# Two-layer transformer with retention, differential and memory attention, and SwiGLU

A Trainium2 kernel in Tile, and a series of changes to it. Each change is traced through the code, then its result is given.

The kernel runs two layers over 512 tokens: retention in the first, differential attention in the second, each with attention over 256 memory rows, an output projection and a SwiGLU block. Weight chunks arrive by DMA in `wr` pages and are split by ScalarE and VectorE or GpSimd into high and low parts, `wh` and `wl`; `mm3` forms each product from three matmuls into PSUM banks. Activations, norms and softmax pieces live in tagged SBUF pages with a fixed number of slots per tag. The main code emits projections, while `Weave` interleaves generator streams for heads and norms by a modelled clock. The counters in `free` limit how many pages the streams hold, and the framework adds the semaphores from the tile accesses.

## The inputs

The reference program's inputs, by name, type and shape:

~~~text
x: float32 [1, 512, 1024]
mem: float32 [1, 256, 1024]
attn_norm_w: float32 [2, 1024]
w_in: float32 [2, 1024, 2560]
w_out: float32 [2, 1024, 1024]
mem_norm_w: float32 [1024]
w_mem_kv: float32 [2, 1024, 512]
mem_q_norm_w: float32 [2, 64]
mem_k_norm_w: float32 [2, 64]
ret_gn_w: float32 [1, 6, 128]
diff_q_norm_w: float32 [1, 64]
diff_k_norm_w: float32 [1, 64]
diff_lambda_q1: float32 [1, 64]
diff_lambda_k1: float32 [1, 64]
diff_lambda_q2: float32 [1, 64]
diff_lambda_k2: float32 [1, 64]
diff_subln_w: float32 [1, 128]
ffn_norm_w: float32 [2, 1024]
w_gate_up: float32 [2, 1024, 5632]
w_down: float32 [2, 2816, 1024]
~~~

## The kernel

This version passes the check below.

~~~python
import heapq
import math
from contextlib import ExitStack
import numpy as np
import concourse.bass as bass
import concourse.tile as tile
from concourse import mybir
from concourse._compat import with_exitstack
from concourse.masks import make_identity
F32 = mybir.dt.float32
F32R = mybir.dt.float32r
AF = mybir.ActivationFunctionType
ALU = mybir.AluOpType
AX = mybir.AxisListType
P = 128
D = 1024
T = 512
M = 256
KT = D // P
TT = T // P
DEPTH = 2
H = 6
HM = 4
DH = 64
MAIN = 768
FFN = 2816
NF = FFN // P
EPS = 1e-6
LAM_INIT = 0.8 - 0.6 * math.exp(-0.3)
SUBS = ((0, 8), (8, 16), (16, 22))
CW = 1024
C_ATT, C_FFN, C_MEM = 0, 16, 32
C_MQ, C_MK, C_GN, C_DQ, C_DK, C_SUB, C_LAM = 40, 42, 44, 50, 51, 52, 53
NPAR = C_LAM + 4 * DH
def in_blocks(layer):
    r = lambda a, n: list(range(a, a + n))
    if layer == 0:
        out = [("v1", r(1280, 256) + r(2304, 256)), ("v0", r(768, 512))]
        for p in range(3):
            out += [(f"q{p}", r(p * P, P)), (f"k{p}", r(384 + p * P, P))]
        out += [(f"g{h}", r(1536 + h * P, P)) for h in range(H)]
    else:
        q0, q1, q2 = [(f"qk{p}", r(p * 256, 256) + r(768 + p * 256, 256)) for p in range(3)]
        v0, v1, qc = ("v0", r(1536, 512)), ("v1", r(2048, 256)), ("qc", r(2304, 256))
        out = [q0, v0, qc, q1, q2, v1]
    return out
KV_AT = (2, 0)
def chunk_specs():
    specs = []
    r = lambda a, n: list(range(a, a + n))
    for l in range(DEPTH):
        for j, (name, cols) in enumerate(in_blocks(l)):
            if j == KV_AT[l]:
                for i in range(4):
                    specs.append((("kv", l, i), "w_mem_kv", l, i * 256, 2, r(0, 512)))
            n = len(cols) // P
            for i in range(n):
                specs.append((("in", l, name, i), "w_in", l, i * (D // n), KT // n, cols))
        for d in range(KT):
            specs.append((("out", l, d), "w_out", l, 0, KT, r(d * P, P)))
        for s, (f0, f1) in enumerate(SUBS):
            for f in range(f0, f1):
                for u in range(2):
                    specs.append((("gu", l, f, u), "w_gate_up", l, 0, KT, r(u * FFN + f * P, P)))
            for d in range(KT):
                specs.append((("down", l, s, d), "w_down", l, f0 * P, f1 - f0, r(d * P, P)))
    return specs
SPECS = chunk_specs()
INDEX = {s[0]: i for i, s in enumerate(SPECS)}
DELAY = {("pe", "act"): 0.20, ("pe", "dve"): 0.20, ("act", "pe"): 0.23, ("act", "dve"): 0.14,
         ("act", "pool"): 0.17, ("dve", "pe"): 0.20, ("dve", "act"): 0.13, ("dve", "pool"): 0.16,
         ("pool", "pe"): 0.20, ("pool", "dve"): 0.06, ("pool", "act"): 0.08}
EARLY = 0.3
def region(ap):
    step = ap.ap[0][0]
    lo = ap.offset % step
    return ap.tensor.name, lo, lo + 1 + sum(s * (n - 1) for s, n in ap.ap[1:])
def free_size(ap):
    n = 1
    for d in ap.shape[1:]:
        n *= d
    return n
class Weave:
    def __init__(self):
        self.n, self.q = 0, []
        self.clock = {"pe": 0.0, "dve": 0.0, "act": 0.0, "pool": 0.0, "dma": 0.0}
        self.written = {}
        self.floor = self.last = self.cur = 0.0
    @property
    def t(self):
        return self.clock["pe"]
    def add(self, gen, delay=0.0):
        heapq.heappush(self.q, (self.t + delay, self.n, gen))
        self.n += 1
    def run(self, engine, us, outs, ins):
        start = max(self.clock[engine], self.floor)
        for ap in ins + outs:
            name, lo, hi = region(ap)
            for a, b, end, by in self.written.get(name, ()):
                if a < hi and lo < b and by != engine:
                    start = max(start, end + DELAY.get((by, engine), 0.0))
        end = self.clock[engine] = start + us
        for ap in outs:
            name, lo, hi = region(ap)
            w = [z for z in self.written.get(name, ()) if z[0] < lo or z[1] > hi]
            self.written[name] = w + [(lo, hi, end, engine)]
        self.last = end
        self.cur = max(self.cur, end + 0.2)
    def backlog(self):
        return max(self.clock["dve"], self.clock["act"]) - self.t
    def step(self):
        due, _, gen = heapq.heappop(self.q)
        self.clock["pe"] = max(self.t, due - EARLY)
        self.cur = 0.0
        try:
            delay = next(gen)
        except StopIteration:
            return
        due = max(self.t, self.cur) if delay is None else self.t + delay
        heapq.heappush(self.q, (due, self.n, gen))
        self.n += 1
    def pump(self):
        while self.q and self.q[0][0] <= self.t + EARLY:
            self.step()
    def until(self, cond):
        for _ in range(100000):
            if cond():
                return
            self.step()
        raise RuntimeError("the side streams wait for each other")
class Engine:
    def __init__(self, weave, name, engine):
        self.weave, self.name, self.engine = weave, name, engine
    def __getattr__(self, op):
        call = getattr(self.engine, op)
        def go(out, *args, **kw):
            named = [v for k, v in kw.items() if isinstance(v, bass.AP) and k != "accum_out"]
            ins = [v for v in args if isinstance(v, bass.AP)] + named
            outs = [out] + [v for k, v in kw.items() if k == "accum_out"]
            n = free_size(ins[0] if op == "tensor_reduce" else out)
            if self.name == "pe":
                us = max(0.107, n * 0.000417) * (1 if ins[0].dtype == F32R or op == "transpose" else 4)
            elif self.name == "act":
                us = 0.09 + 0.00084 * n + 0.19 * ("accum_out" in kw)
            elif self.name == "pool":
                us = 0.3 + 0.165 * n if kw.get("op") == ALU.pow else 0.17 + 0.0021 * n
            elif self.name == "dma":
                us = n * P * 4 / 360e3
            else:
                us = 0.07 + 0.00104 * n + 0.06 * any(free_size(v) == 1 and n > 1 for v in ins[1:])
            self.weave.run(self.name, us, outs, ins)
            return call(out, *args, **kw)
        return go
@with_exitstack
def body(ctx: ExitStack, tc: tile.TileContext, x_d, mem_d, w_d, par_d, dec_d, ali_d, out_d):
    nc = tc.nc
    const = ctx.enter_context(tc.tile_pool(name="const", bufs=1))
    sb = ctx.enter_context(tc.tile_pool(name="sb", bufs=1))
    ps = ctx.enter_context(tc.tile_pool(name="ps", bufs=1, space=bass.MemoryType.PSUM))
    W = Weave()
    V, A, G = Engine(W, "dve", nc.vector), Engine(W, "act", nc.scalar), Engine(W, "pool", nc.gpsimd)
    TE, DMA = Engine(W, "pe", nc.tensor), Engine(W, "dma", nc.sync)
    uid = [0]
    def nm(s):
        uid[0] += 1
        return f"{s}_{uid[0]}"
    def page(tag, shape, bufs, dt=F32):
        return sb.tile(shape, dt, tag=tag, name=nm(tag), bufs=bufs)
    CAP = {"wk": 12, "qk": 16, "zo": 6, "tab": 3, "ps": 8, "acc": 4, "o": 2}
    free = dict(CAP)
    banks = [0.0] * CAP["ps"]
    def need(tag, n, also=None):
        W.until(lambda: free[tag] >= n and (also is None or free[also] >= n))
        for z in (tag, also) if also else (tag,):
            free[z] -= n
    def take(**tags):
        while any(free[tag] < n for tag, n in tags.items()):
            yield 0.5
        for tag, n in tags.items():
            free[tag] -= n
    def give(tag, n):
        free[tag] += n
        if tag == "ps":
            for _ in range(n):
                heapq.heappush(banks, W.last)
    def wk(shape, dt=F32):
        return page("wk", shape, CAP["wk"] + 1, dt)
    def qk(shape, dt=F32R):
        return page("qk", shape, CAP["qk"], dt)
    def zo(shape, dt=F32):
        return page("zo", shape, CAP["zo"], dt)
    def tab(shape):
        return page("tab", shape, 3)
    def small(n):
        return page("sm", [P, n], 24)
    def bank():
        b = ps.tile([P, 512], F32, tag="ps", name=nm("ps"), bufs=CAP["ps"])
        W.written[region(b[:, :])[0]] = [(0, 512, heapq.heappop(banks), "dve")]
        return b
    def acc():
        need("ps", 1, "acc")
        return bank()
    def f(ap):
        return ap.bitcast(F32)
    ident = const.tile([P, P], F32, name="ident")
    make_identity(nc, ident)
    ones = const.tile([P, P], F32, name="ones")
    nc.vector.memset(ones, 1.0)
    mhalf = const.tile([P, 16], F32, name="mhalf")
    nc.vector.memset(mhalf, -0.5)
    mvH = const.tile([P, 2, HM, P], F32R, name="mvH")
    mvL = const.tile([P, 2, HM, P], F32R, name="mvL")
    nc.gpsimd.memset(f(mvH), 0.0)
    nc.gpsimd.memset(f(mvL), 0.0)
    mkH = const.tile([P, 2, M], F32R, name="mkH")
    mkL = const.tile([P, 2, M], F32R, name="mkL")
    xT = [const.tile([P, T], F32, name=f"xT{k}") for k in range(KT)]
    par = const.tile([P, NPAR], F32, name="par")
    der = const.tile([P, 8], F32, name="der")
    def col(c):
        return par[:, c:c + 1]
    def mm3(out, a, b, start, stop):
        (aH, aL), (bH, bL) = a, b
        TE.matmul(out, lhsT=aH, rhs=bH, start=start, stop=False)
        TE.matmul(out, lhsT=aH, rhs=bL, start=False, stop=False)
        TE.matmul(out, lhsT=aL, rhs=bH, start=False, stop=stop)
    def transpose(out, src):
        TE.transpose(out, src, ident)
    def split_h(dH, src, scale=None):
        if scale is None:
            A.activation(dH, src, AF.Copy)
        else:
            A.activation(dH, src, AF.Copy, scale=scale)
    def split_l(dH, dL, src, scale=None):
        if scale is None:
            V.tensor_tensor(dL, src, f(dH), op=ALU.subtract)
        else:
            V.scalar_tensor_tensor(dL, src, scale, f(dH), op0=ALU.mult, op1=ALU.subtract)
    def split(dH, dL, src, scale=None):
        split_h(dH, src, scale)
        split_l(dH, dL, src, scale)
    def split_later(*parts):
        for dH, _, *src in parts:
            split_h(dH, *src)
        yield
        for p in parts:
            split_l(*p)
    def power(dst, src, n):
        G.tensor_tensor(dst, src, mhalf[:, :n], op=ALU.pow)
    loaded, staged = {}, {}
    def stage_load(i):
        if i in loaded or i >= len(SPECS):
            return
        n = SPECS[i][4] * len(SPECS[i][5])
        raw = page("wr", [P, CW], 3)
        parts = 2 if i < 4 else 1
        cuts = [slice(j * n // parts, (j + 1) * n // parts) for j in range(parts)]
        for s in cuts:
            DMA.dma_start(raw[:, s], w_d[i][:, s])
        loaded[i] = raw, cuts, n
    def stage(i):
        if i in staged or i >= len(SPECS):
            return
        stage_load(i)
        raw, cuts, n = loaded[i]
        W.floor = W.t
        wH = page("wh", [P, CW], 3, F32R)
        wL = page("wl", [P, CW], 3, F32R)
        for s in cuts:
            split_h(wH[:, s], raw[:, s])
            if SPECS[i][0][0] == "in" and SPECS[i][0][1] == 1:
                G.tensor_tensor(wL[:, s], raw[:, s], f(wH[:, s]), op=ALU.subtract)
            else:
                split_l(wH[:, s], wL[:, s], raw[:, s])
        W.floor = 0.0
        staged[i] = [t[:, :n].rearrange("p (k n) -> p k n", k=SPECS[i][4]) for t in (wH, wL)]
    def chunk(*key):
        i = INDEX[key]
        for j in range(3 if i > 3 else 1):
            stage(i + j)
        return staged.pop(i)
    def xw_page():
        return page("xw", [P, T], 2 * KT, F32R)
    def add_square(sq_sum, s, first):
        if first:
            A.activation(sq_sum, s, AF.Square)
        else:
            sq = tab([P, T])[:, :sq_sum.shape[1]]
            A.activation(sq, s, AF.Square)
            G.tensor_tensor(sq_sum, sq_sum, sq, op=ALU.add)
    def sum_squares(srcs, ntok):
        sq_sum = tab([P, T])[:, :ntok]
        for k, s in enumerate(srcs):
            add_square(sq_sum, s, k == 0)
        return sq_sum
    class Norm:
        pass
    def token_norm(srcs, ntok, out, bc=False, sq_sum=None):
        n = ntok // P
        if sq_sum is None:
            sq_sum = sum_squares(srcs, ntok)
        yield
        yield from take(ps=1)
        pr = bank()
        for t in range(n):
            TE.matmul(pr[:, t:t + 1], lhsT=sq_sum[:, t * P:(t + 1) * P], rhs=ones[:, 0:1], start=True, stop=True)
        m, e, r = [page("r", [P, TT], 8)[:, :n] for _ in range(3)]
        V.tensor_scalar(m, pr[:, :n], 1.0 / D, EPS, op0=ALU.mult, op1=ALU.add)
        V.tensor_scalar(e, m, EPS, None, op0=ALU.mult)
        power(r, m, n)
        give("ps", 1)
        out.m, out.em, out.r = m, e, r
        if bc:
            yield from take(wk=1)
            diag = wk([P, T])
            for t in range(TT):
                V.tensor_scalar(diag[:, t * P:(t + 1) * P], ident, r[:, t:t + 1], None, op0=ALU.mult)
            yield
            give("wk", 1)
            yield from take(ps=1)
            pb = bank()
            TE.matmul(pb, lhsT=ones, rhs=diag, start=True, stop=True)
            out.bc = tab([P, T])
            A.activation(out.bc, pb, AF.Copy)
            give("ps", 1)
    def norm_x(c, bc=False):
        xw = []
        for k in range(KT):
            h_, l_ = xw_page(), xw_page()
            split(h_, l_, xT[k], scale=col(c + k))
            xw.append((h_, l_))
        nrm = Norm()
        W.add(token_norm(xT, T, nrm, bc))
        W.pump()
        return xw, nrm
    def first_norm(c, nrm):
        xw, sq_sum = [], tab([P, T])
        def before(i):
            for k in (2 * i, 2 * i + 1):
                h_, l_ = xw_page(), xw_page()
                split(h_, l_, xT[k], scale=col(c + k))
                xw.append((h_, l_))
            for k in (2 * i, 2 * i + 1):
                add_square(sq_sum, xT[k], k == 0)
            if i == 3:
                W.add(token_norm(None, T, nrm, sq_sum=sq_sum))
        return xw, before
    def tok_block(layer, name, xw, evac, before=lambda i: None):
        accs = []
        for i in range(4):
            before(i)
            wH, wL = chunk("in", layer, name, i)
            for t in range(TT):
                ts = slice(t * P, (t + 1) * P)
                if i == 0:
                    accs.append(acc())
                for kk in range(2):
                    k = 2 * i + kk
                    mm3(accs[t], (xw[k][0][:, ts], xw[k][1][:, ts]), (wH[:, kk, :], wL[:, kk, :]), k == 0, k == KT - 1)
                if i == 3:
                    evac(t, accs[t])
                W.pump()
    def tok_block_half(layer, name, xw, evac):
        ws = [chunk("in", layer, name, i) for i in range(2)]
        for t in range(TT):
            a = acc()
            ts = slice(t * P, (t + 1) * P)
            for k in range(KT):
                w = ws[k // 4]
                mm3(a[:, :256], (xw[k][0][:, ts], xw[k][1][:, ts]), (w[0][:, k % 4, :], w[1][:, k % 4, :]), k == 0, k == KT - 1)
                if k == KT - 1:
                    evac(t, a[:, :256])
                if k % 4 == 3:
                    W.pump()
    def feat_tile(a, w, acts, first=True, last=True):
        for i, (k, act) in enumerate(acts):
            mm3(a, (w[0][:, k, :], w[1][:, k, :]), act, first and i == 0, last and i == len(acts) - 1)
            W.pump()
    def group_norm(src, em, groups, dst):
        n = groups * DH
        sq = wk([P, n])
        A.activation(sq, src, AF.Square)
        ms = small(groups)
        V.tensor_reduce(ms, sq.rearrange("p (g d) -> p g d", d=DH), axis=AX.X, op=ALU.add)
        mt, q = small(groups), small(groups)
        V.tensor_scalar(mt, ms, 1.0 / DH, em, op0=ALU.mult, op1=ALU.add)
        power(q, mt, groups)
        yield
        V.tensor_tensor(dst.rearrange("p (g d) -> p g d", d=DH), src.rearrange("p (g d) -> p g d", d=DH),
                                q.unsqueeze(2).to_broadcast([P, groups, DH]), op=ALU.mult)
    def head_norm(z, po, em):
        sq = wk([P, TT, P])
        A.activation(sq, po.rearrange("p (t e) -> p t e", t=TT), AF.Square)
        ms, mt, q = small(TT), small(TT), small(TT)
        V.tensor_reduce(ms, sq, axis=AX.X, op=ALU.add)
        V.scalar_tensor_tensor(mt, ms, 1.0 / P, em, op0=ALU.mult, op1=ALU.add)
        power(q, mt, TT)
        yield
        V.tensor_tensor(z, po.rearrange("p (t e) -> p t e", t=TT), q.unsqueeze(2).to_broadcast([P, TT, P]), op=ALU.mult)
    def mem_load(layer):
        if layer == 0:
            free["qk"] -= 8
            hs, ls = [[qk([P, 2, M]) for _ in range(4)] for _ in range(2)]
        else:
            hs, ls = [[page("v", [P, 3, M], 8, F32R) for _ in range(3)] for _ in range(2)]
        raws = [zo([P, 2, M]) for _ in range(4)]
        n = 2 if layer == 0 else 3
        wm = [(hs[k // n][:, k % n, :], ls[k // n][:, k % n, :]) for k in range(KT)]
        srcs = [raws[k // 2][:, k % 2, :] for k in range(KT)]
        def load(kp):
            DMA.dma_start(raws[kp], mem_d[kp])
        def prepare(kp):
            for k in (2 * kp, 2 * kp + 1):
                split(*wm[k], srcs[k], scale=col(C_MEM + k))
        return wm, srcs, load, prepare
    def mem_kv(layer, mem, before=lambda i: None):
        wm, srcs, load, prepare = mem
        need("ps", 2, "o")
        accs = [bank() for _ in range(2)]
        for i in range(4):
            before(i)
            wH, wL = chunk("kv", layer, i)
            for m in range(2):
                ms = slice(m * P, (m + 1) * P)
                for kk in range(2):
                    k = 2 * i + kk
                    mm3(accs[m], (wm[k][0][:, ms], wm[k][1][:, ms]), (wH[:, kk, :], wL[:, kk, :]), k == 0, k == KT - 1)
                    W.pump()
        if layer == 0:
            give("qk", 8)
        mem_norm = Norm()
        W.add(mem_side(layer, accs, srcs, mem_norm), 1.0)
        return mem_norm
    def mem_side(layer, accs, srcs, nrm):
        for m in range(2):
            for par_ in range(2):
                src = accs[m][:, 256:512].rearrange("p (a b d) -> p a b d", a=2, b=2)[:, :, par_, :]
                o = slice(par_ * DH, (par_ + 1) * DH)
                dH, dL = [z[:, m].rearrange("p (a b) d -> p a b d", b=2)[:, :, par_, o] for z in (mvH, mvL)]
                split(dH, dL, src)
        yield from token_norm(srcs, M, nrm)
        yield from take(wk=2)
        mkn = []
        for m in range(2):
            mkn.append(wk([P, 256]))
            yield from group_norm(accs[m][:, :256], nrm.em[:, m:m + 1], 4, mkn[m])
        give("ps", 2)
        give("o", 2)
        yield
        for m in range(2):
            yield from take(ps=1)
            pt = bank()
            for hp in range(2):
                transpose(pt[:, hp * P:(hp + 1) * P], mkn[m][:, hp * P:(hp + 1) * P])
            ms = slice(m * P, (m + 1) * P)
            split(mkH[:, :, ms], mkL[:, :, ms], pt[:, :256].rearrange("p (a b) -> p a b", a=2), scale=col(C_MK + layer))
            give("ps", 1)
            yield
        give("wk", 2)
        nrm.done = True
    def qc_evac(layer, t, a, nrm, qcs):
        while not hasattr(nrm, "r"):
            yield 1.0
        yield from take(wk=1)
        qn = wk([P, 256])
        yield from group_norm(a, nrm.em[:, t:t + 1], 4, qn)
        give("ps", 1)
        give("acc", 1)
        yield
        yield from take(ps=1)
        pt = bank()
        for hp in range(2):
            transpose(pt[:, hp * P:(hp + 1) * P], qn[:, hp * P:(hp + 1) * P])
        ts = slice(t * P, (t + 1) * P)
        yield from split_later((qcs[0][:, :, ts], qcs[1][:, :, ts], pt[:, :256].rearrange("p (a b) -> p a b", a=2),
                                der[:, layer:layer + 1]))
        give("wk", 1)
        give("ps", 1)
        qcs[2].append(t)
    def qc_pages():
        return page("qc", [P, 2, T], 2, F32R), page("qc", [P, 2, T], 2, F32R), []
    def mem_attention(qcs, mem_norm, opage, done, pages):
        while len(qcs[2]) < TT or not hasattr(mem_norm, "done"):
            yield 1.0
        yield
        for hp in range(2):
            yield from take(ps=1, o=1)
            po = bank()
            for par_ in range(2):
                rows = slice(par_ * DH, (par_ + 1) * DH)
                hm = 2 * hp + par_
                yield from take(wk=6)
                pts = [wk([P, 2, M]) for _ in range(2)]
                sums, rs = small(4), small(4)
                yield from take(ps=2)
                scs = [bank(), bank()]
                for t in range(TT):
                    mm3(scs[t // 2][:, t % 2 * M:(t % 2 + 1) * M], (qcs[0][rows, hp, t * P:(t + 1) * P], qcs[1][rows, hp, t * P:(t + 1) * P]),
                        (mkH[rows, hp, :], mkL[rows, hp, :]), True, True)
                for tp in range(2):
                    mn = small(2)
                    V.tensor_reduce(mn, scs[tp].rearrange("p (a m) -> p a m", a=2), axis=AX.X, op=ALU.min)
                    for u in range(2):
                        A.activation(pts[tp][:, u, :], scs[tp][:, u * M:(u + 1) * M], AF.Exp, bias=mn[:, u:u + 1],
                                     scale=-1.0, accum_out=sums[:, 2 * tp + u:2 * tp + u + 1])
                give("ps", 2)
                yield
                V.reciprocal(rs, sums)
                for t in range(TT):
                    p_ = pts[t // 2][:, t % 2, :]
                    V.tensor_scalar(p_, p_, rs[:, t:t + 1], None, op0=ALU.mult)
                yield
                parts = []
                for m in range(2):
                    yield from take(ps=1)
                    tb = bank()
                    for t in range(TT):
                        transpose(tb[:, t * P:(t + 1) * P], pts[t // 2][:, t % 2, m * P:(m + 1) * P])
                    pH, pL = wk([P, T], F32R), wk([P, T], F32R)
                    yield from split_later((pH, pL, tb, mem_norm.r[:, m:m + 1]))
                    give("ps", 1)
                    parts.append((pH, pL))
                    yield
                for m in range(2):
                    mm3(po, (mvH[:, m, hm, :], mvL[:, m, hm, :]), parts[m], par_ == 0 and m == 0, par_ == 1 and m == 1)
                give("wk", 6)
            yield from pages()
            oH, oL = opage(), opage()
            yield from split_later((oH, oL, po))
            give("ps", 1)
            give("o", 1)
            done.append((oH, oL))
    def transpose_head(z):
        tb = bank()
        for t in range(TT):
            transpose(tb[:, t * P:(t + 1) * P], z[:, t, :])
        return tb
    def retention_layer(layer, xw, nrm, mem, before):
        vt = [(page("v", [P, MAIN], 8, F32R), page("v", [P, MAIN], 8, F32R)) for _ in range(TT)]
        qcs = qc_pages()
        oT, om, sg = {}, [], {}
        r2 = page("r", [P, TT], 8)
        def evac_v1(t, a):
            split(vt[t][0][:, 512:], vt[t][1][:, 512:], a[:, :256])
            W.add(qc_evac(layer, t, a[:, 256:512], nrm, qcs))
        tok_block(layer, "v1", xw, evac_v1, before)
        for i in range(4):
            mem[2](i)
        def evac_v0(t, a):
            split(vt[t][0][:, :512], vt[t][1][:, :512], a)
            give("ps", 1)
            give("acc", 1)
        tok_block(layer, "v0", xw, evac_v0)
        mem_norm = mem_kv(layer, mem, mem[3])
        W.until(lambda: hasattr(nrm, "r"))
        V.tensor_tensor(r2, nrm.r, nrm.r, op=ALU.mult)
        diag = wk([P, T])
        for t in range(TT):
            V.tensor_scalar(diag[:, t * P:(t + 1) * P], ident, nrm.r[:, t:t + 1], None, op0=ALU.mult)
        need("ps", 1)
        pb = bank()
        TE.matmul(pb, lhsT=ones, rhs=diag, start=True, stop=True)
        give("ps", 1)
        need("tab", 1)
        rb = tab([P, T])
        A.activation(rb, pb, AF.Copy)
        pairs = set()
        def qk_proj(p):
            res = []
            for c in "qk":
                a = acc()
                feat_tile(a, chunk("in", layer, f"{c}{p}", 0), list(enumerate(xw)))
                W.until(lambda: free["qk"] >= 7)
                need("qk", 2)
                pairs.add(f"{c}{p}")
                h_, l_ = qk([P, T]), qk([P, T])
                split(h_, l_, a)
                give("ps", 1)
                give("acc", 1)
                res.append((h_, l_))
            return res
        def attend(h, qh, kh):
            rows = slice((h % 2) * DH, (h % 2 + 1) * DH)
            yield from take(tab=1, qk=5)
            dec = tab([P, T])
            DMA.dma_start(dec, dec_d[h])
            big = [(qk([P, T]), qk([P, T])) for _ in range(2)]
            mid = qk([P, 2, 2 * P])
            place = [(big[0][0], big[0][1]), (big[1][0][:, :3 * P], big[1][1][:, :3 * P]),
                     (mid[:, 0, :], mid[:, 1, :]), (big[1][0][:, 3 * P:], big[1][1][:, 3 * P:])]
            sds = []
            yield from take(wk=4)
            for t in range(TT):
                n = T - t * P
                yield from take(ps=1)
                sc = bank()
                js = slice(t * P, (t + 1) * P)
                mm3(sc[:, :n], (kh[0][rows, js], kh[1][rows, js]), (qh[0][rows, t * P:], qh[1][rows, t * P:]), True, True)
                sds.append(wk([P, T])[:, :n])
                V.scalar_tensor_tensor(sds[t], sc[:, :n], r2[:, t:t + 1], dec[:, :n], op0=ALU.mult, op1=ALU.mult)
                give("ps", 1)
                split_h(place[t][0], sds[t])
                if t:
                    split_l(*place[t - 1], sds[t - 1])
                if t == 1:
                    yield
            give("tab", 1)
            if h % 2:
                give("qk", 4)
            yield
            split_l(*place[3], sds[3])
            started[0] = h + 1
            give("wk", 4)
            yield
            yield from take(ps=1, wk=1)
            po = bank()
            es = slice(h * P, (h + 1) * P)
            for b in range(TT):
                mm3(po[:, b * P:], (vt[b][0][:, es], vt[b][1][:, es]), place[b], b == 0, b == TT - 1)
            oe = wk([P, T])
            A.activation(oe, po, AF.Copy)
            give("qk", 5)
            give("ps", 1)
            yield
            yield from take(ps=1, zo=1)
            po = bank()
            for t in range(TT):
                transpose(po[:, t * P:(t + 1) * P], oe[:, t * P:(t + 1) * P])
            give("wk", 1)
            z = zo([P, TT, P])
            yield from head_norm(z, po, nrm.em)
            give("ps", 1)
            yield
            while h not in sg:
                yield 1.0
            yield from out_pages()
            yield from take(ps=1)
            tb = transpose_head(z)
            y = sg[h]
            V.scalar_tensor_tensor(y, tb, col(C_GN + h), y, op0=ALU.mult, op1=ALU.mult)
            give("ps", 1)
            oH, oL = qk([P, T]), qk([P, T])
            yield from split_later((oH, oL, y))
            oT[h] = (oH, oL)
            give("zo", 1)
            give("wk", 1)
        started = [0]
        def out_pages():
            while free["qk"] < (2 if started[0] == H else 7 if "k2" in pairs else 11):
                yield 0.5
            yield from take(qk=2)
        def lane(p, qh, kh):
            for h in (2 * p, 2 * p + 1):
                while started[0] < h or W.backlog() > 4.0:
                    yield 0.5
                W.add(attend(h, qh, kh))
                yield 1.0
        W.add(mem_attention(qcs, mem_norm, lambda: qk([P, T]), om, out_pages))
        for p in range(3):
            qh, kh = qk_proj(p)
            W.add(lane(p, qh, kh), 2.0)
        for h in range(H):
            a = acc()
            feat_tile(a, chunk("in", layer, f"g{h}", 0), list(enumerate(xw)))
            W.until(lambda: free["wk"] >= 6)
            need("wk", 1)
            y = wk([P, T])
            V.tensor_tensor(y, a, rb, op=ALU.mult)
            give("ps", 1)
            give("acc", 1)
            A.activation(y, y, AF.Silu)
            sg[h] = y
        return oT, om
    def diff_layer(layer, xw, nrm, mem_norm):
        lam, subw, dqn = der[:, 2:3], der[:, 3:4], der[:, 4:5]
        vt = [(page("v", [P, MAIN], 8, F32R), page("v", [P, MAIN], 8, F32R)) for _ in range(TT)]
        qcs = qc_pages()
        oT, om = {}, []
        vready = [set(), set()]
        def evac_v0(t, a):
            W.until(lambda: hasattr(nrm, "r"))
            split(vt[t][0][:, :512], vt[t][1][:, :512], a, scale=nrm.r[:, t:t + 1])
            give("ps", 1)
            give("acc", 1)
            vready[0].add(t)
        def evac_v1(t, a):
            W.until(lambda: hasattr(nrm, "r"))
            split(vt[t][0][:, 512:], vt[t][1][:, 512:], a, scale=nrm.r[:, t:t + 1])
            give("ps", 1)
            give("acc", 1)
            vready[1].add(t)
        def evac_qk(res, t, a, ready):
            while not hasattr(nrm, "r"):
                yield 0.5
            yield from take(wk=1)
            n_ = wk([P, 512])
            yield from group_norm(a, nrm.em[:, t:t + 1], 8, n_)
            give("ps", 1)
            give("acc", 1)
            yield
            yield from take(ps=1)
            pt = bank()
            for i in range(4):
                transpose(pt[:, i * P:(i + 1) * P], n_[:, i * P:(i + 1) * P])
            ts = slice(t * P, (t + 1) * P)
            yield from split_later(*((res[i][0][:, ts], res[i][1][:, ts], pt[:, i * P:(i + 1) * P],
                                      dqn if i < 2 else col(C_DK)) for i in range(4)))
            give("wk", 1)
            give("ps", 1)
            ready.append(t)
        def qk_proj(p):
            res, ready = [], []
            def evac(t, a):
                if t == 0:
                    need("qk", 8)
                    res.extend((qk([P, T]), qk([P, T])) for _ in range(4))
                W.add(evac_qk(res, t, a, ready))
            tok_block(layer, f"qk{p}", xw, evac)
            W.add(lane(p, res, ready))
        def unit(h, a, qT, kT, st):
            n = (a + 1) * P
            u = a // 2
            ts = slice(a * P, (a + 1) * P)
            es = slice(h * P, (h + 1) * P)
            pages = st["pages"][u]
            if u == 0:
                pr = [pages[c][:, a * P:a * P + n] for c in range(2)]
            else:
                pr = [pages[2 * (a - 2) + c][:, :n] for c in range(2)]
            st["p"][a] = pr[0]
            mn, s1, rho = small(2), small(2), small(1)
            yield from take(ps=2)
            scs = []
            for c in range(2):
                rows = slice(c * DH, (c + 1) * DH)
                scs.append(bank())
                mm3(scs[c][:, :n], (qT[0][rows, ts], qT[1][rows, ts]), (kT[0][rows, :n], kT[1][rows, :n]), True, True)
            if a == TT - 1:
                give("qk", 4)
            for c in range(2):
                V.tensor_tensor_reduce(pr[c], scs[c][:, :n], st["ali"][:, T - n:], scale=1.0, scalar=3.0e38,
                                       op0=ALU.add, op1=ALU.min, accum_out=mn[:, c:c + 1])
                dst = st["s0"][:, a:a + 1] if c == 0 else s1[:, 0:1]
                A.activation(pr[c], pr[c], AF.Exp, bias=mn[:, c:c + 1], scale=-1.0, accum_out=dst)
            give("ps", 2)
            st["started"] = a + 1
            if a == TT - 1:
                give("tab", 1)
            yield
            V.reciprocal(s1[:, 1:2], s1[:, 0:1])
            V.scalar_tensor_tensor(rho, st["s0"][:, a:a + 1], lam, s1[:, 1:2], op0=ALU.mult, op1=ALU.mult)
            V.scalar_tensor_tensor(pr[0], pr[1], rho, pr[0], op0=ALU.mult, op1=ALU.add)
            st["done"].add(a)
            if a % 2 == 0:
                return
            yield
            while a - 1 not in st["done"]:
                yield 0.5
            yield from take(ps=u + 1)
            parts = []
            for i in range(u + 1):
                pt = bank()
                w = 0
                for b in (2 * i, 2 * i + 1):
                    for t in (a - 1, a):
                        if b <= t:
                            transpose(pt[:, w:w + P], st["p"][t][:, b * P:(b + 1) * P])
                            w += P
                parts.append((pt, w))
            parts = [(wk([P, T], F32R)[:, :w], wk([P, T], F32R)[:, :w], pt[:, :w]) for pt, w in parts]
            yield from split_later(*parts)
            give("ps", u + 1)
            yield
            while st["av"] != u or a not in vready[h // 4]:
                yield 0.5
            if u == 0:
                yield from take(ps=1, o=1)
                st["po"] = bank()
            st["av"] += 1
            po = st["po"]
            for b in range(a + 1):
                lo = P if b == a else 0
                w = b % 2 * 2 * P
                part = [z[:, w:w + 2 * P - lo] for z in parts[b // 2][:2]]
                mm3(po[:, (a - 1) * P + lo:(a + 1) * P], (vt[b][0][:, es], vt[b][1][:, es]), part, b == 0, b == a)
            give("wk", 2 * u + 2)
            if a < TT - 1:
                return
            yield from take(wk=1)
            oe = wk([P, T])
            A.activation(oe, po, AF.Copy)
            give("ps", 1)
            give("o", 1)
            yield
            yield from take(ps=1, zo=1, **({"qk": 2} if h < 4 else {}))
            po = bank()
            for t in range(TT):
                transpose(po[:, t * P:(t + 1) * P], oe[:, t * P:(t + 1) * P])
            give("wk", 1)
            es0 = small(TT)
            V.scalar_tensor_tensor(es0, st["s0"], EPS, st["s0"], op0=ALU.mult, op1=ALU.mult)
            z = zo([P, TT, P])
            yield from head_norm(z, po, es0)
            give("ps", 1)
            yield
            yield from take(ps=1)
            tb = transpose_head(z)
            o = qk if h < 4 else lambda s: xw_page()
            oH, oL = o([P, T]), o([P, T])
            yield from split_later((oH, oL, tb, subw))
            give("ps", 1)
            oT[h] = (oH, oL)
            give("zo", 1)
        lanes = []
        def lane(p, res, ready):
            while len(ready) < TT or len(lanes) < p:
                yield 1.0
            yield
            for i in range(2):
                yield from take(tab=1)
                st = {"ali": tab([P, T]), "s0": page("s0", [P, TT], 4), "av": 0, "started": 0, "p": {}, "done": set(),
                      "pages": [[], []]}
                DMA.dma_start(st["ali"], ali_d[2 * p + i])
                for a in range(TT):
                    while free["wk"] < 6 + 2 * (a // 2) or st["started"] < a or W.backlog() > 4.0:
                        yield 0.5
                    if a != 1:
                        yield from take(wk=2)
                        st["pages"][a // 2] += [wk([P, T]) for _ in range(2)]
                    W.add(unit(2 * p + i, a, res[i], res[2 + i], st))
                    yield 0.5
            lanes.append(p)
        W.add(mem_attention(qcs, mem_norm, lambda: zo([P, T], F32R), om, lambda: take(zo=2)))
        for name, _ in in_blocks(layer):
            if name == "v0":
                tok_block(layer, name, xw, evac_v0)
            elif name == "v1":
                tok_block_half(layer, name, xw, evac_v1)
            elif name == "qc":
                tok_block_half(layer, name, xw, lambda t, a: W.add(qc_evac(layer, t, a, nrm, qcs)))
            else:
                qk_proj(int(name[2]))
        return oT, om
    def add_x(d, a, last):
        V.tensor_tensor(xT[d], a, xT[d], op=ALU.add)
        give("ps", 1)
        give("acc", 1)
        if last:
            DMA.dma_start(out_d[d], xT[d])
    def out_proj(layer, oT, om, early):
        late = [h for h in range(H) if h not in early]
        def acts(heads):
            W.until(lambda: all(h in oT for h in heads))
            return [(h, oT[h]) for h in heads]
        def mems():
            W.until(lambda: len(om) == 2)
            return [(H + i, om[i]) for i in range(2)]
        ws, accs = [], []
        for d in range(3):
            ws.append(chunk("out", layer, d))
            accs.append(acc())
            feat_tile(accs[d], ws[d], acts(early) + mems(), True, False)
        for d in range(3):
            feat_tile(accs[d], ws[d], acts(late), False, True)
            add_x(d, accs[d], False)
        for d in range(3, KT):
            w = chunk("out", layer, d)
            a = acc()
            feat_tile(a, w, acts(early) + mems() + acts(late))
            add_x(d, a, False)
        free.update(CAP)
    def swiglu(accs, rb):
        gu = [wk([P, T]), wk([P, T])]
        for u in range(2):
            V.tensor_tensor(gu[u], accs[u], rb, op=ALU.mult)
            give("ps", 1)
            give("acc", 1)
        A.activation(gu[0], gu[0], AF.Silu)
        G.tensor_tensor(gu[1], gu[0], gu[1], op=ALU.mult)
        yH, yL = qk([P, T]), qk([P, T])
        split(yH, yL, gu[1])
        return yH, yL
    def ffn(layer):
        xw, nrm = norm_x(C_FFN + 8 * layer, True)
        for s, (f0, f1) in enumerate(SUBS):
            ys, pending = [], []
            for f_ in range(f0, f1):
                accs = [acc(), acc()]
                for u in range(2):
                    feat_tile(accs[u], chunk("gu", layer, f_, u), list(enumerate(xw)))
                pending.append(accs)
                if not hasattr(nrm, "bc") and len(pending) < 2:
                    continue
                W.until(lambda: hasattr(nrm, "bc"))
                ys += [swiglu(accs, nrm.bc) for accs in pending]
                pending = []
            for d in range(KT):
                a = acc()
                feat_tile(a, chunk("down", layer, s, d), list(enumerate(ys)))
                add_x(d, a, layer == DEPTH - 1 and s == len(SUBS) - 1)
    warm = small(1)
    A.activation(warm, ones[:, 0:1], AF.Exp)
    nc.scalar.dma_start(par, par_d)
    need("ps", 1)
    pw = bank()
    for _ in range(10):
        TE.matmul(pw[:, :P], lhsT=ones, rhs=ones, start=True, stop=True)
    give("ps", 1)
    for i in range(4):
        for k in (2 * i, 2 * i + 1):
            DMA.dma_start(xT[k], x_d[k])
        if i < 3:
            stage_load(i)
    prod = wk([P, 2 * DH])
    lsum, lexp = small(2), small(2)
    lv = par[:, C_LAM:].rearrange("p (a b d) -> p a b d", a=2, b=2)
    V.tensor_tensor(prod.rearrange("p (a d) -> p a d", a=2), lv[:, :, 0, :], lv[:, :, 1, :], op=ALU.mult)
    V.tensor_reduce(lsum, prod.rearrange("p (a d) -> p a d", a=2), axis=AX.X, op=ALU.add)
    A.activation(lexp, lsum, AF.Exp)
    V.tensor_scalar(der[:, 0:2], par[:, C_MQ:C_MQ + 2], -(DH ** -0.5), None, op0=ALU.mult)
    V.tensor_tensor(der[:, 2:3], lexp[:, 1:2], lexp[:, 0:1], op=ALU.subtract)
    V.tensor_scalar(der[:, 2:3], der[:, 2:3], -LAM_INIT, None, op0=ALU.add)
    V.tensor_scalar(der[:, 3:4], col(C_SUB), 1.0 - LAM_INIT, None, op0=ALU.mult)
    V.tensor_scalar(der[:, 4:5], col(C_DQ), -(DH ** -0.5), None, op0=ALU.mult)
    nrm = Norm()
    xw, before = first_norm(C_ATT, nrm)
    out_proj(0, *retention_layer(0, xw, nrm, mem_load(0), before), [0, 1, 2, 3])
    ffn(0)
    mem1 = mem_load(1)
    for i in range(4):
        mem1[2](i)
        mem1[3](i)
    mem_norm = mem_kv(1, mem1)
    xw, nrm = norm_x(C_ATT + 8)
    out_proj(1, *diff_layer(1, xw, nrm, mem_norm), [0, 1, 2, 3])
    ffn(1)
def tables():
    p = np.arange(P)[:, None]
    c = np.arange(T)[None, :]
    dec = np.zeros((H, P, T), np.float32)
    ali = np.zeros((H, P, T), np.float32)
    for h in range(H):
        g = np.log(1.0 - 2.0 ** (-5.0 - h))
        d = np.exp(g * np.abs(c - p)) * 0.125
        dec[h] = np.where((p >= 64) & (c < 64), 0.0, d).astype(np.float32)
        slope = np.float32(2.0 ** (-8.0 * (h + 1) / H))
        b = slope * np.abs(p + 384 - c).astype(np.float32)
        ali[h] = np.where((p < 64) & (c >= 448), np.float32(1.0e38), b)
    return dec, ali
def lay_out(inp):
    x = np.ascontiguousarray(inp["x"][0].T).reshape(KT, P, T)
    mem = np.ascontiguousarray(inp["mem"][0].T.reshape(4, 2, P, M).transpose(0, 2, 1, 3))
    w = np.zeros((len(SPECS), P, CW), np.float32)
    for i, (_, name, l, row, kk, cols) in enumerate(SPECS):
        a = inp[name][l][row:row + kk * P][:, cols]
        n = a.shape[1]
        w[i, :, :kk * n] = a.reshape(kk, P, n).transpose(1, 0, 2).reshape(P, kk * n)
    par = np.zeros((P, NPAR), np.float32)
    for l in range(DEPTH):
        par[:, C_ATT + 8 * l:C_ATT + 8 * l + 8] = inp["attn_norm_w"][l].reshape(KT, P).T
        par[:, C_FFN + 8 * l:C_FFN + 8 * l + 8] = inp["ffn_norm_w"][l].reshape(KT, P).T
        par[:, C_MQ + l] = np.tile(inp["mem_q_norm_w"][l], 2)
        par[:, C_MK + l] = np.tile(inp["mem_k_norm_w"][l], 2)
    par[:, C_MEM:C_MEM + 8] = inp["mem_norm_w"].reshape(KT, P).T
    par[:, C_GN:C_GN + H] = inp["ret_gn_w"][0].T
    par[:, C_DQ] = np.tile(inp["diff_q_norm_w"][0], 2)
    par[:, C_DK] = np.tile(inp["diff_k_norm_w"][0], 2)
    par[:, C_SUB] = inp["diff_subln_w"][0]
    lam = [inp[f"diff_lambda_{n}"][0] for n in ("q1", "k1", "q2", "k2")]
    par[:, C_LAM:] = np.broadcast_to(np.concatenate(lam)[None], (P, 4 * DH))
    return x, mem, w, par
def kernel(**inputs):
    import concourse.bacc as _bacc
    from concourse.bass_utils import run_bass_kernel_spmd as _run
    inp = {k: np.asarray(v) for k, v in inputs.items()}
    arrays = dict(zip(("x_t", "mem_t", "w_t", "par_t"), lay_out(inp)))
    arrays["dec_t"], arrays["ali_t"] = tables()
    nc = _bacc.Bacc("TRN2", target_bir_lowering=False, num_devices=1)
    aps = [nc.dram_tensor(k, a.shape, F32, kind="ExternalInput").ap() for k, a in arrays.items()]
    out = nc.dram_tensor("out_t", (KT, P, T), F32, kind="ExternalOutput").ap()
    with tile.TileContext(nc) as tc:
        body(tc, *aps, out)
    r = _run(nc, [arrays], core_ids=[0])
    y = np.asarray(r.results[0]["out_t"]).reshape(D, T)
    return np.ascontiguousarray(y.T).reshape(1, T, D)
~~~

## The check

Each version is built for the chip and then run in the instruction-level simulator with its race detector on. The run must end, and the outputs must be finite and agree with the reference within bounds. A version can fail by a data race (a PSUM bank conflict among them), a semaphore race, a deadlock, NaN or inf, wrong values, a read of memory that it has not written, or a refusal by the build. The simulator fills memory that was never written with NaN and refuses most reads of bytes that still belong to an earlier tile. Tile gives a tile its slot at its first write; tiles of one tag take their slots in the order in which the code first writes them, while other ready work may be reordered; a deadlock over slots is found when the kernel is built.

## Change 1, to the kernel above

~~~diff
--- before.py
+++ after.py
@@ -192,7 +192,7 @@
     def tab(shape):
         return page("tab", shape, 3)
     def small(n):
-        return page("sm", [P, n], 24)
+        return page("sm", [P, n], 34)
     def bank():
         b = ps.tile([P, 512], F32, tag="ps", name=nm("ps"), bufs=CAP["ps"])
         W.written[region(b[:, :])[0]] = [(0, 512, heapq.heappop(banks), "dve")]
@@ -274,10 +274,13 @@
                 split_l(wH[:, s], wL[:, s], raw[:, s])
         W.floor = 0.0
         staged[i] = [t[:, :n].rearrange("p (k n) -> p k n", k=SPECS[i][4]) for t in (wH, wL)]
-    def chunk(*key):
+    def chunk(*key, ahead=2):
         i = INDEX[key]
-        for j in range(3 if i > 3 else 1):
+        for j in range(ahead + 1 if i > 3 else 1):
             stage(i + j)
+        top = max(staged)
+        for j in range(top + 1, top + 3):
+            stage_load(j)
         return staged.pop(i)
     def xw_page():
         return page("xw", [P, T], 2 * KT, F32R)
@@ -295,15 +298,19 @@
         return sq_sum
     class Norm:
         pass
-    def token_norm(srcs, ntok, out, bc=False, sq_sum=None):
+    def token_norm(srcs, ntok, out, bc=False, sq_sum=None, after=lambda: None):
         n = ntok // P
         if sq_sum is None:
+            yield from take(tab=2)
             sq_sum = sum_squares(srcs, ntok)
+        give("tab", 1)
+        after()
         yield
         yield from take(ps=1)
         pr = bank()
         for t in range(n):
             TE.matmul(pr[:, t:t + 1], lhsT=sq_sum[:, t * P:(t + 1) * P], rhs=ones[:, 0:1], start=True, stop=True)
+        give("tab", 1)
         m, e, r = [page("r", [P, TT], 8)[:, :n] for _ in range(3)]
         V.tensor_scalar(m, pr[:, :n], 1.0 / D, EPS, op0=ALU.mult, op1=ALU.add)
         V.tensor_scalar(e, m, EPS, None, op0=ALU.mult)
@@ -316,10 +323,10 @@
             for t in range(TT):
                 V.tensor_scalar(diag[:, t * P:(t + 1) * P], ident, r[:, t:t + 1], None, op0=ALU.mult)
             yield
-            give("wk", 1)
-            yield from take(ps=1)
+            yield from take(ps=1, tab=1)
             pb = bank()
             TE.matmul(pb, lhsT=ones, rhs=diag, start=True, stop=True)
+            give("wk", 1)
             out.bc = tab([P, T])
             A.activation(out.bc, pb, AF.Copy)
             give("ps", 1)
@@ -335,6 +342,7 @@
         return xw, nrm
     def first_norm(c, nrm):
         xw, sq_sum = [], tab([P, T])
+        free["tab"] -= 2
         def before(i):
             for k in (2 * i, 2 * i + 1):
                 h_, l_ = xw_page(), xw_page()
@@ -361,7 +369,7 @@
                     evac(t, accs[t])
                 W.pump()
     def tok_block_half(layer, name, xw, evac):
-        ws = [chunk("in", layer, name, i) for i in range(2)]
+        ws = [chunk("in", layer, name, i, ahead=2 - i) for i in range(2)]
         for t in range(TT):
             a = acc()
             ts = slice(t * P, (t + 1) * P)
@@ -404,6 +412,7 @@
         else:
             hs, ls = [[page("v", [P, 3, M], 8, F32R) for _ in range(3)] for _ in range(2)]
         raws = [zo([P, 2, M]) for _ in range(4)]
+        free["zo"] -= 4
         n = 2 if layer == 0 else 3
         wm = [(hs[k // n][:, k % n, :], ls[k // n][:, k % n, :]) for k in range(KT)]
         srcs = [raws[k // 2][:, k % 2, :] for k in range(KT)]
@@ -438,7 +447,7 @@
                 o = slice(par_ * DH, (par_ + 1) * DH)
                 dH, dL = [z[:, m].rearrange("p (a b) d -> p a b d", b=2)[:, :, par_, o] for z in (mvH, mvL)]
                 split(dH, dL, src)
-        yield from token_norm(srcs, M, nrm)
+        yield from token_norm(srcs, M, nrm, after=lambda: give("zo", 4))
         yield from take(wk=2)
         mkn = []
         for m in range(2):
@@ -584,6 +593,7 @@
             yield from take(tab=1, qk=5)
             dec = tab([P, T])
             DMA.dma_start(dec, dec_d[h])
+            yield 3.0
             big = [(qk([P, T]), qk([P, T])) for _ in range(2)]
             mid = qk([P, 2, 2 * P])
             place = [(big[0][0], big[0][1]), (big[1][0][:, :3 * P], big[1][1][:, :3 * P]),
@@ -803,6 +813,8 @@
             yield from head_norm(z, po, es0)
             give("ps", 1)
             yield
+            while h >= 4 and not projected:
+                yield 0.5
             yield from take(ps=1)
             tb = transpose_head(z)
             o = qk if h < 4 else lambda s: xw_page()
@@ -811,19 +823,21 @@
             give("ps", 1)
             oT[h] = (oH, oL)
             give("zo", 1)
-        lanes = []
+        lanes, projected = [], []
         def lane(p, res, ready):
             while len(ready) < TT or len(lanes) < p:
                 yield 1.0
             yield
             for i in range(2):
                 yield from take(tab=1)
-                st = {"ali": tab([P, T]), "s0": page("s0", [P, TT], 4), "av": 0, "started": 0, "p": {}, "done": set(),
+                st = {"ali": tab([P, T]), "s0": page("s0", [P, TT], 6), "av": 0, "started": 0, "p": {}, "done": set(),
                       "pages": [[], []]}
                 DMA.dma_start(st["ali"], ali_d[2 * p + i])
                 for a in range(TT):
                     while free["wk"] < 6 + 2 * (a // 2) or st["started"] < a or W.backlog() > 4.0:
                         yield 0.5
+                    if a == 0 and i == 0:
+                        yield 3.0
                     if a != 1:
                         yield from take(wk=2)
                         st["pages"][a // 2] += [wk([P, T]) for _ in range(2)]
@@ -840,6 +854,7 @@
                 tok_block_half(layer, name, xw, lambda t, a: W.add(qc_evac(layer, t, a, nrm, qcs)))
             else:
                 qk_proj(int(name[2]))
+        projected.append(True)
         return oT, om
     def add_x(d, a, last):
         V.tensor_tensor(xT[d], a, xT[d], op=ALU.add)
@@ -857,12 +872,13 @@
             return [(H + i, om[i]) for i in range(2)]
         ws, accs = [], []
         for d in range(3):
-            ws.append(chunk("out", layer, d))
+            ws.append(chunk("out", layer, d, ahead=2 - d))
             accs.append(acc())
             feat_tile(accs[d], ws[d], acts(early) + mems(), True, False)
         for d in range(3):
             feat_tile(accs[d], ws[d], acts(late), False, True)
             add_x(d, accs[d], False)
+            stage(INDEX["out", layer, d] + 3)
         for d in range(3, KT):
             w = chunk("out", layer, d)
             a = acc()
@@ -978,7 +994,7 @@
     nc = _bacc.Bacc("TRN2", target_bir_lowering=False, num_devices=1)
     aps = [nc.dram_tensor(k, a.shape, F32, kind="ExternalInput").ap() for k, a in arrays.items()]
     out = nc.dram_tensor("out_t", (KT, P, T), F32, kind="ExternalOutput").ap()
-    with tile.TileContext(nc) as tc:
+    with tile.TileContext(nc) as tc, tc.manual_schedule():
         body(tc, *aps, out)
     r = _run(nc, [arrays], core_ids=[0])
     y = np.asarray(r.results[0]["out_t"]).reshape(D, T)
~~~

The change builds the kernel under `tc.manual_schedule()`, counts `tab` and `zo` pages more fully, prefetches `wr` loads, limits staging with `ahead`, adds waits, and enlarges `sm` and `s0`. Two things are to be checked: whether each `wh`/`wl` page staged by `chunk` and `out_proj` takes a slot whose last matmul is already emitted, and whether the `tab`, `zo` and `wk` counts cover every live page.

With `ahead=2`, `chunk` writes page `i + 2` after all matmuls on chunk `i - 1` are emitted, so `i` to `i + 2` fill three slots. `tok_block_half` uses `ahead` 2, then 1: its two chunks and the next one. `out_proj` uses 2, 1, 0, and `stage(INDEX["out", layer, d] + 3)` follows the late matmuls of `d`, whose slot it takes. After a call, at most two `wr` pages from `top + 1` onward await a split.

`token_norm` takes two `tab` pages and returns them after the sum and after its matmuls; `out.bc` is counted, and `first_norm` subtracts two. `mem_load` subtracts four `zo` pages, which `after()` returns behind `sum_squares`, their last reader. In `unit`, two or four split pages inherit the `wk` count of score pages already transposed. A norm's uncounted `sq` lives within one step, in the thirteenth slot. The uncounted `diag` of `retention_layer` meets four `qc_evac` pages, two of `mem_side` and one `sq`: 8 of 13. `swiglu`'s two live with no stream beside them. Six `s0` slots serve six heads, and heads 4 and 5 write `xw` pages after `projected` is set, behind the last projection matmuls that read `xw`. Each slot wait traced here points to earlier instructions.

Verdict: it passes the check.

Result: the version passed the check.

## Change 2, to the kernel above

~~~diff
--- before.py
+++ after.py
@@ -98,7 +98,7 @@
             name, lo, hi = region(ap)
             for a, b, end, by in self.written.get(name, ()):
                 if a < hi and lo < b and by != engine:
-                    start = max(start, end + DELAY.get((by, engine), 0.0))
+                    start = max(start, end + DELAY.get((by, engine), 2.0))
         end = self.clock[engine] = start + us
         for ap in outs:
             name, lo, hi = region(ap)
@@ -139,7 +139,7 @@
             outs = [out] + [v for k, v in kw.items() if k == "accum_out"]
             n = free_size(ins[0] if op == "tensor_reduce" else out)
             if self.name == "pe":
-                us = max(0.107, n * 0.000417) * (1 if ins[0].dtype == F32R or op == "transpose" else 4)
+                us = max(0.107, n * 0.000417 * (1 if op == "transpose" or kw["rhs"].dtype == F32R else 4))
             elif self.name == "act":
                 us = 0.09 + 0.00084 * n + 0.19 * ("accum_out" in kw)
             elif self.name == "pool":
@@ -148,6 +148,8 @@
                 us = n * P * 4 / 360e3
             else:
                 us = 0.07 + 0.00104 * n + 0.06 * any(free_size(v) == 1 and n > 1 for v in ins[1:])
+            if self.name == "dma":
+                self.weave.clock["dma"] = max(self.weave.clock["dma"], self.weave.t)
             self.weave.run(self.name, us, outs, ins)
             return call(out, *args, **kw)
         return go
@@ -192,7 +194,7 @@
     def tab(shape):
         return page("tab", shape, 3)
     def small(n):
-        return page("sm", [P, n], 24)
+        return page("sm", [P, n], 32)
     def bank():
         b = ps.tile([P, 512], F32, tag="ps", name=nm("ps"), bufs=CAP["ps"])
         W.written[region(b[:, :])[0]] = [(0, 512, heapq.heappop(banks), "dve")]
~~~

The change alters the `Weave` cost model, with a default delay of 2.0, a new matmul cost and a DMA clock tied to the PE clock, and gives `sm` 32 slots. Two things are to be checked: whether the uncounted `tab` pages of `token_norm` and `first_norm` still get slots in the new emission order, and whether 32 `sm` and four `s0` slots admit every first write without a cycle.

`first_norm` keeps two `tab` pages live, `sq_sum` and one square, and `W.until(lambda: hasattr(nrm, "r"))` puts the matmuls on that sum before `rb`. `mem_side` sums in one step, so `rb`, its sum and a square make three. Seven Pool adds of 0.71 us delay that sum's matmul by 5 us; the first `dec` follows two projections of 24 × 0.21 us plus 2.0, and a second waits for `started[0]`. In layer 1 two sums and a square make three, and `ali` follows `nrm.r`.

Across a yield `sm` holds one `q` per norm (four under `acc`, six under `zo`, one in `mem_side`), at most eight `s1`, and `sums`: 20. One step adds three: 23 of 32.

A head starts at `free["wk"] >= 6`, and an unfinished one holds 6, 4 or 1. A fifth `s0` needs four heads at `oe`. Each then wants one bank, one `zo` (two remain beside `mem_attention`'s four) and two `qk` (eight remain beside pair 2's), while the new head wants two banks. The oldest reaches `es0` first, and the one slot that it releases is enough.

Verdict: it passes the check.

Result: the version passed the check.

## Change 3, on top of change 1

~~~diff
--- before.py
+++ after.py
@@ -98,7 +98,7 @@
             name, lo, hi = region(ap)
             for a, b, end, by in self.written.get(name, ()):
                 if a < hi and lo < b and by != engine:
-                    start = max(start, end + DELAY.get((by, engine), 0.0))
+                    start = max(start, end + DELAY.get((by, engine), 2.0))
         end = self.clock[engine] = start + us
         for ap in outs:
             name, lo, hi = region(ap)
@@ -148,6 +148,8 @@
                 us = n * P * 4 / 360e3
             else:
                 us = 0.07 + 0.00104 * n + 0.06 * any(free_size(v) == 1 and n > 1 for v in ins[1:])
+            if self.name == "dma":
+                self.weave.clock["dma"] = max(self.weave.clock["dma"], self.weave.t)
             self.weave.run(self.name, us, outs, ins)
             return call(out, *args, **kw)
         return go
@@ -192,7 +194,7 @@
     def tab(shape):
         return page("tab", shape, 3)
     def small(n):
-        return page("sm", [P, n], 34)
+        return page("sm", [P, n], 48)
     def bank():
         b = ps.tile([P, 512], F32, tag="ps", name=nm("ps"), bufs=CAP["ps"])
         W.written[region(b[:, :])[0]] = [(0, 512, heapq.heappop(banks), "dve")]
~~~

The change gives unlisted engine pairs a default delay of 2.0, holds the modelled DMA clock at or above the PE clock, and raises `sm` from 34 to 48 slots. Two things are to be checked: whether 48 `sm` slots hold all tiles live at once in the new fixed emission order, and whether the uncounted `wk` pages, such as `diag` in `retention_layer`, fit the one spare slot.

`small(groups)` with `groups` 8 is the largest `sm` tile: 32 bytes per partition, so 48 slots take 1.5 KiB. The other tags of `sb` are `wk` 13 × 2 = 26 KiB, `qk` 32, `zo` 12, `tab` 6, `wr`, `wh` and `wl` 12 each, `xw` 32, `v` 24 and `qc` 8, together 176. `r` and `s0` tiles of 16 bytes are padded to 32, so 8 and 6 slots add 0.25 and 0.1875. The pool asks for 177.9375 KiB.

`const` holds `ident` and `ones` 1 KiB, `mhalf` 64 bytes, `mvH` and `mvL` 8 KiB, `mkH` and `mkL` 4, `xT` 16, `par` 309 floats padded to 1248 bytes, and `der` 32 bytes: 30.3125 KiB. The sum is 208.25 KiB. The Trainium skill's page "SBUF — State Buffer" gives 224 KiB less a 16 KiB descriptor scratch, 208. With 34 slots the version it starts from needs 207.8125.

The `diag` page and the new clock have no part in this. `sb` finds no room, so no `sm` or `wk` slot is handed out and the build cannot go on.

Verdict: the build refuses it.

Result: the version was refused by the build.

~~~text
ValueError: Not enough space for pool "sb" with 177.9375 kb per partition, max_allocated=0 in MemoryType.SB. There was 177.53125 kb per partition left
  Pool allocated at kernel.py:160
  line 1000, in kernel: body(tc, *aps, out)
~~~

## Change 4, on top of change 1

~~~diff
--- before.py
+++ after.py
@@ -98,7 +98,7 @@
             name, lo, hi = region(ap)
             for a, b, end, by in self.written.get(name, ()):
                 if a < hi and lo < b and by != engine:
-                    start = max(start, end + DELAY.get((by, engine), 0.0))
+                    start = max(start, end + DELAY.get((by, engine), 2.0))
         end = self.clock[engine] = start + us
         for ap in outs:
             name, lo, hi = region(ap)
@@ -148,6 +148,8 @@
                 us = n * P * 4 / 360e3
             else:
                 us = 0.07 + 0.00104 * n + 0.06 * any(free_size(v) == 1 and n > 1 for v in ins[1:])
+            if self.name == "dma":
+                self.weave.clock["dma"] = max(self.weave.clock["dma"], self.weave.t)
             self.weave.run(self.name, us, outs, ins)
             return call(out, *args, **kw)
         return go
@@ -369,7 +371,7 @@
                     evac(t, accs[t])
                 W.pump()
     def tok_block_half(layer, name, xw, evac):
-        ws = [chunk("in", layer, name, i, ahead=2 - i) for i in range(2)]
+        ws = [chunk("in", layer, name, i) for i in range(2)]
         for t in range(TT):
             a = acc()
             ts = slice(t * P, (t + 1) * P)
~~~

The change raises the default modelled delay to 2.0, ties the DMA clock to the PE clock, and lets both `chunk` calls in `tok_block_half` stage two chunks ahead. Two things are to be checked: whether the fourth `wh`/`wl` page staged there gets a slot without waiting on matmuls emitted later in the manual order, and whether 34 `sm` slots suffice for the new emission order.

Layer 1 meets `tok_block_half` first at `qc`. The call for its piece 0 leaves `qc` 0, `qc` 1 and `qk1` 0 in the three `wh` slots. The call for piece 1 now runs with `ahead=2` too, so `split_h` writes a fourth page, for `qk1` 1, before the `for t` loop. Every `t` reads `ws[0]`, whose slot is freed only after `t = 3`, `k = 3`.

`tc.manual_schedule()` keeps each engine's emitted order, so ACT stops at that `split_h`. On PE, `W.pump()` after `t = 0` starts `qc_evac`; its `Square` stands behind the split on ACT, and its `qn` feeds transposes on PE. By the modelled costs, counted from an idle ACT and Pool, `qn` is ready at 7.1 us and `t = 2` ends at 3 × 24 × 0.107 = 7.7 us, so the transposes precede `t = 3`; the `unit` streams of `lane` put more ACT-fed transposes between the same matmuls. PE waits for ACT, ACT for the slot, and the slot for PE. The three `wr` pages, the held piece's and the next two, stay full and stop the loads as well.

The held split reads only `raw`, so the 34 `sm` slots have no part in the circle.

Verdict: it deadlocks.

Result: the version deadlocked.

~~~text
DeadlockException: Deadlock detected!
Tile wh_1093_5333 (needed by I-5335, InstActivation from kernel.py::154) is waiting for a slot of tag 'wh' of pool 'sb' (bufs=3); all of that tag's slots are held by wh_1044_5128, wh_1056_5189, wh_1090_5327.
Tile wr_1143_5564 (needed by I-5565, InstDMACopy from kernel.py::154) is waiting for a slot of tag 'wr' of pool 'sb' (bufs=3); all of that tag's slots are held by wr_1058_5193, wr_1092_5331, wr_1095_5337.
If the tiles on a line above must be live at the same time, raise bufs= for their tag or give some of them another tag.
  line 999, in kernel: with tile.TileContext(nc) as tc, tc.manual_schedule():
~~~

## Change 5, on top of change 1

~~~diff
--- before.py
+++ after.py
@@ -98,7 +98,7 @@
             name, lo, hi = region(ap)
             for a, b, end, by in self.written.get(name, ()):
                 if a < hi and lo < b and by != engine:
-                    start = max(start, end + DELAY.get((by, engine), 0.0))
+                    start = max(start, end + DELAY.get((by, engine), 2.0))
         end = self.clock[engine] = start + us
         for ap in outs:
             name, lo, hi = region(ap)
@@ -148,6 +148,8 @@
                 us = n * P * 4 / 360e3
             else:
                 us = 0.07 + 0.00104 * n + 0.06 * any(free_size(v) == 1 and n > 1 for v in ins[1:])
+            if self.name == "dma":
+                self.weave.clock["dma"] = max(self.weave.clock["dma"], self.weave.t)
             self.weave.run(self.name, us, outs, ins)
             return call(out, *args, **kw)
         return go
@@ -872,13 +874,12 @@
             return [(H + i, om[i]) for i in range(2)]
         ws, accs = [], []
         for d in range(3):
-            ws.append(chunk("out", layer, d, ahead=2 - d))
+            ws.append(chunk("out", layer, d))
             accs.append(acc())
             feat_tile(accs[d], ws[d], acts(early) + mems(), True, False)
         for d in range(3):
             feat_tile(accs[d], ws[d], acts(late), False, True)
             add_x(d, accs[d], False)
-            stage(INDEX["out", layer, d] + 3)
         for d in range(3, KT):
             w = chunk("out", layer, d)
             a = acc()
@@ -994,7 +995,7 @@
     nc = _bacc.Bacc("TRN2", target_bir_lowering=False, num_devices=1)
     aps = [nc.dram_tensor(k, a.shape, F32, kind="ExternalInput").ap() for k, a in arrays.items()]
     out = nc.dram_tensor("out_t", (KT, P, T), F32, kind="ExternalOutput").ap()
-    with tile.TileContext(nc) as tc, tc.manual_schedule():
+    with tile.TileContext(nc) as tc:
         body(tc, *aps, out)
     r = _run(nc, [arrays], core_ids=[0])
     y = np.asarray(r.results[0]["out_t"]).reshape(D, T)
~~~

The change adjusts the modelled delays and DMA clock, drops `tc.manual_schedule()`, and returns `out_proj` to staging two chunks ahead at every call. Two things are to be checked: whether the `wh`/`wl` pages staged while `ws` awaits the late heads can wait for slots without blocking those heads, and whether the `wr` prefetches and other tagged first writes, in code order, leave Tile's scheduler an acyclic order.

In `out_proj` the call at `d = 0` stages `out` 0 to 2 in the three `wh` and `wl` slots; those at `d = 1` and `d = 2` stage `out` 3 and 4. Page 3 waits for the late matmuls on `ws[0]`, hence for heads 4 and 5. Those heads write `wk`, `ps`, `tab`, `s0`, `zo`, `qk`, `xw` and `sm` tiles and read no chunk page. Without `tc.manual_schedule()` the waiting split does not hold back ready ACT work behind it, so the heads finish, `ws[0]` is released, and page 3 is written, then page 4.

`wr` pages are loaded and split in index order. `out` 3, 4 and 5 fill three slots, and the load of `out` 6 waits for the split of 3, the same release. No head's instruction depends on that load.

The other tags fit in code order: `token_norm` and `first_norm` count their `tab` pages, `mem_load` its four `zo`, `tok_block_half` still stages three pages, and six `s0` slots serve six heads. The earliest unfinished instruction outside the staging chain always finds a slot, so no circle forms.

Verdict: it passes the check.

Result: the version passed the check.

## Change 6, on top of change 1

~~~diff
--- before.py
+++ after.py
@@ -98,7 +98,7 @@
             name, lo, hi = region(ap)
             for a, b, end, by in self.written.get(name, ()):
                 if a < hi and lo < b and by != engine:
-                    start = max(start, end + DELAY.get((by, engine), 0.0))
+                    start = max(start, end + DELAY.get((by, engine), 2.0))
         end = self.clock[engine] = start + us
         for ap in outs:
             name, lo, hi = region(ap)
@@ -148,6 +148,8 @@
                 us = n * P * 4 / 360e3
             else:
                 us = 0.07 + 0.00104 * n + 0.06 * any(free_size(v) == 1 and n > 1 for v in ins[1:])
+            if self.name == "dma":
+                self.weave.clock["dma"] = max(self.weave.clock["dma"], self.weave.t)
             self.weave.run(self.name, us, outs, ins)
             return call(out, *args, **kw)
         return go
@@ -278,9 +280,9 @@
         i = INDEX[key]
         for j in range(ahead + 1 if i > 3 else 1):
             stage(i + j)
-        top = max(staged)
-        for j in range(top + 1, top + 3):
-            stage_load(j)
+        for j in range(3, 5):
+            if ahead == 2 and i > 0:
+                stage_load(i + j)
         return staged.pop(i)
     def xw_page():
         return page("xw", [P, T], 2 * KT, F32R)
@@ -369,7 +371,7 @@
                     evac(t, accs[t])
                 W.pump()
     def tok_block_half(layer, name, xw, evac):
-        ws = [chunk("in", layer, name, i, ahead=2 - i) for i in range(2)]
+        ws = [chunk("in", layer, name, i) for i in range(2)]
         for t in range(TT):
             a = acc()
             ts = slice(t * P, (t + 1) * P)
~~~

The change adjusts the modelled delays and DMA clock, makes `chunk` prefetch `i + 3` and `i + 4` conditionally, and lets both `tok_block_half` calls stage two ahead. Two things are to be checked: whether every chunk's `wr` page, the first four chunks' included, gets one of three slots before its split, and whether the fourth `wh`/`wl` page in `tok_block_half` gets a slot without waiting on later-emitted matmuls.

Before any `chunk` call, `stage_load` puts pieces 0, 1 and 2, all of `v1`, in the three `wr` slots. `chunk` for `i = 0` loads nothing, since `i > 0` is false. For `i = 1` it stages piece 1 and loads `i + 3` and `i + 4`, pieces 4 and 5; for `i = 2` it stages piece 2 and loads piece 6. Pieces 4, 5 and 6 take the slots that the splits of 0, 1 and 2 free. Piece 3 is first loaded by `stage(3)`, after them.

Its DMA therefore waits for a split of 4, 5 or 6. The first of these is `stage(4)`, called for `v0` after the whole `v1` loop. `tc.manual_schedule()` keeps `split_h` of piece 3 ahead of that of piece 4 on ACT. The DMA waits for piece 4's slot, that slot for ACT, and ACT at piece 3 for the DMA: the circle is closed.

`tok_block_half` holds a second fault: its second call writes a fourth `wh` page ahead of the matmuls on `ws[0]`, with three slots. It runs only in layer 1, so the first block of layer 0 stops earlier.

Verdict: it deadlocks.

Result: the version deadlocked.

~~~text
DeadlockException: Deadlock detected!
Tile wr_69_311 (needed by I-312, InstDMACopy from kernel.py::154) is waiting for a slot of tag 'wr' of pool 'sb' (bufs=3); all of that tag's slots are held by wr_52_223, wr_53_225, wr_62_271.
If the tiles on a line above must be live at the same time, raise bufs= for their tag or give some of them another tag.
  line 999, in kernel: with tile.TileContext(nc) as tc, tc.manual_schedule():
~~~
